# A change to a kernel

A Trainium2 kernel in raw Bass for eight cores. Each change is traced through the code before it is run; then its result is given, and at the end why.

## The inputs

From the reference program:

~~~python
D_MODEL = 2048
BATCH = 1
SEQ = 256
DEPTH = 1
MEM_LEN = 256
EPS = 1e-6
SGU_HEADS = 8
SGU_DIM = 128
SGU_CHUNK = 128
SGU_WIDTH = SGU_HEADS * SGU_DIM
DIFF_HEADS = 8
DIFF_QK_DIM = 64
DIFF_V_DIM = 128
DIFF_WIDTH = DIFF_HEADS * DIFF_V_DIM
DIFF_QK_WIDTH = DIFF_HEADS * 2 * DIFF_QK_DIM
Q_BLOCK = 128
MIX_WIDTH = SGU_WIDTH + DIFF_WIDTH
IN_WIDTH = 2 * SGU_WIDTH + 2 * DIFF_QK_WIDTH + DIFF_WIDTH
REL_BUCKETS = 32
REL_MAX_DIST = 128
CROSS_HEADS = 4
CROSS_HEAD_DIM = D_MODEL // CROSS_HEADS
PEER_HEADS = 8
PEER_NKEYS = 128
PEER_N_EXPERTS = PEER_NKEYS * PEER_NKEYS
PEER_QDIM = 256
PEER_HALF = PEER_QDIM // 2
PEER_TOPK = 16
PEER_CHUNK = 128
kernel_name = "hybrid_sgu_diffattn_peer_layer"
~~~

The reference program's inputs, by name, type and shape, before any split over the cores:

~~~text
x: float32 [1, 256, 2048]
mem: float32 [1, 256, 2048]
norm_mix_g: float32 [1, 2048]
w_in: float32 [1, 2048, 5120]
sgu_norm_g: float32 [1, 8, 128]
sgu_w: float32 [1, 8, 128, 128]
sgu_b: float32 [1, 8, 128]
q_norm_g: float32 [1, 64]
k_norm_g: float32 [1, 64]
lambda_q1: float32 [1, 64]
lambda_k1: float32 [1, 64]
lambda_q2: float32 [1, 64]
lambda_k2: float32 [1, 64]
diff_subln_g: float32 [1, 128]
rel_bias: float32 [32, 8]
w_out: float32 [1, 2048, 2048]
norm_cross_g: float32 [1, 2048]
norm_mem_g: float32 [1, 2048]
w_cq: float32 [1, 2048, 2048]
w_ckv: float32 [1, 2048, 4096]
cq_norm_g: float32 [1, 512]
ck_norm_g: float32 [1, 512]
w_co: float32 [1, 2048, 2048]
norm_ffn_g: float32 [1, 2048]
peer_wq: float32 [1, 2048, 2048]
peer_keys: float32 [1, 8, 2, 128, 128]
peer_u: float32 [1, 16384, 2048]
peer_v: float32 [1, 16384, 2048]
~~~

## The kernel

This version passes the check below. Parts that the changes do not touch are left out, as marked.

~~~python
from contextlib import ExitStack
import concourse.bass as bass
from concourse import mybir
ALU = mybir.AluOpType
ACT = mybir.ActivationFunctionType
AX = mybir.AxisListType
F32 = mybir.dt.float32
F32R = mybir.dt.float32r
U32 = mybir.dt.uint32
P = 128
CORES = 8
D = 2048
KC = D // P
TOK = 256
OWN = TOK // CORES
NB = 512
PAIR = 2
UNITS = KC // PAIR
EPS = 1e-6
DIFF_H, DIFF_D, DIFF_V = 8, 64, 128
SGU_H, SGU_D = 8, 128
CROSS_H, CROSS_D = 4, 512
PH, NK, TOPK = 8, 128, 16
LAM_INIT = 0.2
NEG = -1.0e30
LOW = -3.0e38
SPAN = 160
BUCKETS = 32
RAW = 20
NH = 3
LEAD = NH - 1
SLOTS = 9
ULEAD = 6
ULEAD_LAST = 2
EARLY = 8
ROUNDS = 2
AFTER = 34
PICKS = ROUNDS * TOPK
SEGMENTS = ("k0 k0", "k1 q0 q1 k1 q0 q1", "v0 v1 v0 v1", "u0 u1 u0 u1", "d0 d1 c0 d0 c0 d1",
# ... lines 40 to 44 left out
        _r = _next.get(_b, 0)
        _next[_b] = _r + 1
        STEPS.append(None if _b == "pause" else (_b, _r))
SCHEDULE = [unit for unit in STEPS if unit]
AT = {unit: g for g, unit in enumerate(SCHEDULE)}
END = {unit[0]: g for g, unit in enumerate(STEPS) if unit and unit[1] == UNITS - 1}
K0_LATE = 4
ORDER = sorted(END, key=lambda b: END[b] + K0_LATE * (b == "k0"))
NUM = {name: n for n, name in enumerate(ORDER)}
OWN_BLOCKS = [b for b in ORDER if b[0] in "qudoxywp"]
TURN = {name: n for n, name in enumerate(OWN_BLOCKS)}
SOURCE = {"u": ("w_in", 0), "v": ("w_in", 2), "q": ("w_in", 4), "k": ("w_in", 6), "d": ("w_in", 8),
          "c": ("w_ckv", 0), "y": ("w_ckv", 4), "o": ("w_out", 0), "x": ("w_cq", 0), "w": ("w_co", 0), "p": ("peer_wq", 0)}
BANK, BEFORE = {}, {}
# ... lines 59 to 63 left out
WIDE = 2
STREAM = [(b, r) for b, r in SCHEDULE if r % WIDE == 0]
PLACE = {(b, r + j): WIDE * i + j for i, (b, r) in enumerate(STREAM) for j in range(WIDE)}
SPLIT = "kcv"
SPLITS = []
# ... lines 69 to 73 left out
NTH_SPLIT = {key: n for n, key in enumerate(SPLITS)}
SPLIT_UNITS = [(b, r) for kind, b, r in SPLITS if kind == "w"]
NTH_UNIT = {unit: n for n, unit in enumerate(SPLIT_UNITS)}
# ... lines 77 to 80 left out
G_MIX, G_MEM, G_CROSS, G_FFN = 0, 16, 32, 48
CQG, CKG, QG, KG, SUBG, SGG, MASK, SGB, WS, LAMB = 64, 68, 72, 73, 74, 75, 83, 115, 371, 627
SMALL = 883
class Steps:
    def __init__(self, eng, sem):
        self.eng, self.sem, self.n = eng, sem, 0
    def done(self, ins):
        ins.then_inc(self.sem, 1)
        self.n += 1
        return self.n
    def settle(self):
        self.eng.wait_ge(self.sem, self.n)
    def run(self, ins):
        self.done(ins)
        self.settle()
def hybrid_layer(nc, x_rows, x_own, mem, small, onehot, rel_bias, w_in, w_ckv, w_out, w_cq, w_co, peer_wq,
# ... lines 97 to 99 left out
    with ctx:
        def sb(name, shape, dt=F32):
            return ctx.enter_context(nc.sbuf_tensor(name, shape, dt))
        def sem(name):
            return ctx.enter_context(nc.semaphore(name))
        with nc.sbuf_tensor("hn_hi", [P, KC, TOK], F32R) as hn_hi, nc.sbuf_tensor("hn_lo", [P, KC, TOK], F32R) as hn_lo:
            pass
        place = sb("place", [P, 2 * KC * TOK])
        second = sb("second", [P, 6144])
        kd = second[:, 0:2048].rearrange("p (m c) -> p m c", m=2)
        v = second[:, 2048:3072]
        qz = second[:, 3072:4096].rearrange("p (h c) -> p h c", c=P)
        kT = second[:, 4096:6144].rearrange("p (h k) -> p h k", k=TOK)
        squares, v_squares = second[:, 4096:6144], second[:, 0:1024]
        mem_squares = second[:, 0:2048].rearrange("p (k c) -> p k c", c=P)
        k_m = second[:, 0:2048].rearrange("p (b m c) -> p b m c", b=2, m=2)
        kT_m = second[:, 2048:6144].rearrange("p (k m) -> p k m", m=TOK)
        seen = second[:, 2048:6144].rearrange("p (k n) -> p k n", n=DIFF_H * OWN)
        with nc.sbuf_tensor("w_lo", [P, RAW, PAIR * NB], F32R) as w_lo:
            pass
        raw = sb("raw", [P, RAW, PAIR * NB])
        with nc.sbuf_tensor("w_hi", [P, NH, PAIR * NB], F32R) as w_hi:
            pass
        third = sb("third", [P, NH * PAIR * NB])
        natural = sb("natural", [P, 2 * D])
        rows_of = natural[:].rearrange("p (k m c) -> p k m c", m=2, c=P)
        x4 = natural[:, 0:D]
        keysT = natural[:, D:2 * D].rearrange("p (a k) -> p a k", k=NK)
        vd = sb("vd", [P, 2, 1024])
        slots = [a[:, n * D:(n + 1) * D] for a, many in ((place, 4), (second, 3), (third, 1)) for n in range(many)]
        slots.append(vd[:].rearrange("p m c -> p (m c)"))
        copies = vd[:].rearrange("p m c -> p (m c)").rearrange("p (k c) -> p k c", c=P)
        y = sb("y", [P, 2, NB])
        bias = sb("bias", [P, 4, 2, P])
        logit = sb("logit", [P, 4, TOK])
        aT = sb("aT", [P, 2, DIFF_H, OWN])
        h, hg, stat = (sb(n, [P, KC, OWN]) for n in ("h", "hg", "stat"))
        sqo = sb("sqo", [P, KC, OWN])
        eights = sb("eights", [P, 4, 8, OWN])
        qT, qsq, mixed, uT = (eights[:, n] for n in range(4))
        pq = eights[:, 0].rearrange("p (g c) t -> p g c t", c=2)
        smalls = sb("smalls", [P, SMALL])
        relb = sb("relb", [BUCKETS + 1, DIFF_H])
        hot, toep = vd[0:BUCKETS + 1, 0, 0:2 * SPAN], vd[0:DIFF_H, 1, 0:2 * SPAN]
        ident, ones_d, ones_v, ones_c, ones_h = (sb(n, [P, P]) for n in ("ident", "ones_d", "ones_v", "ones_c", "ones_h"))
        sel = sb("sel", [P, 2 * OWN])
        four = sb("four", [P, OWN])
        iota = sb("iota", [P, TOPK])
        rsx, rsm = sb("rsx", [P, 2]), sb("rsm", [P, 2])
        rso = sb("rso", [P, 3, OWN])
        tmp = sb("tmp", [P, 96])
        ssk, ssv, css = tmp[:, 0:32].rearrange("p (m g) -> p m g", m=2), tmp[:, 32:40], tmp[:, 40:48]
        gqk, cgk, subs, lam, coef_c = tmp[:, 48:49], tmp[:, 49:53], tmp[:, 53:54], tmp[:, 54:58], tmp[:, 58:59]
        mx, sm, mss, ssx = tmp[:, 60:64], tmp[:, 64:68], tmp[:, 68:70], tmp[:, 70:72]
        rq = sb("rq", [P, 8 * OWN])
        att = rq[:, 4 * OWN:].rearrange("p (c t) -> p c t", t=OWN)
        cross = vd[:, 0]
        qc, qc2, cq = (cross[:, n * P:(n + 1) * P].rearrange("p (c t) -> p c t", t=OWN) for n in range(3))
        cp, pT = cross[0:OWN, 3 * P:5 * P], cross[:, 5 * P:6 * P].rearrange("p (m t) -> p m t", t=2 * OWN)
        ctx_g = [a.rearrange("p (k t) -> p k t", t=2 * OWN) for a in (vd[:, 1], second[:, 2048:3072])]
        cst = sb("cst", [OWN, 4])
        eps = sb("eps", [P, 1])
        pick = bias[:].rearrange("p a b c -> p (a b c)")
        sc = pick[:, 0:256].rearrange("p (c k) -> p c k", c=2)
        sc_left = pick[:, 256:512].rearrange("p (c k) -> p c k", c=2)
        top = pick[:, 512:544].rearrange("p (c k) -> p c k", c=2)
# ... lines 166 to 170 left out
        cand = logit[:].rearrange("p a b -> p (a b)")[:, 0:256]
        cand_left = logit[:].rearrange("p a b -> p (a b)")[:, 256:512]
        same = logit[:].rearrange("p a b -> p (a b)")[:, 512:768].rearrange("p (k a) -> p k a", a=TOPK)
        index_f, index = sb("index_f", [P, PICKS]), sb("index", [P, PICKS], U32)
        gate, act_u, gsum = sb("gate", [P, PICKS]), sb("act_u", [P, PICKS]), sb("gsum", [P, 4])
        picked = sb("picked", [P, 4, OWN])
        res = raw[:, 0, 0:NB]
        ps = [ctx.enter_context(nc.psum_tensor(f"ps{i}", [P, NB], F32)) for i in range(8)]
        raw_in = [sem(f"raw_in{s}") for s in range(RAW // WIDE)]
        hi_done, lo_done, used, evac = sem("hi_done"), sem("lo_done"), sem("used"), sem("evac")
        turned, turn_read = sem("turned"), sem("turn_read")
        gain_in = sem("gain_in")
        small_in, own_in, keys_in = sem("small_in"), sem("own_in"), sem("keys_in")
        x_in, early_in = [sem(f"x_in{j}") for j in range(5)], [sem(f"early_in{j}") for j in range(WIDE)]
        mem_in = [sem(f"mem_in{j}") for j in range(2)]
        x_turned, mem_turned = sem("x_turned"), sem("mem_turned")
        consts, sels, ident_in = sem("consts"), sem("sels"), sem("ident_in")
        dve_step, act_step, pool_step = sem("dve_step"), sem("act_step"), sem("pool_step")
        x_sums, own_sums, own_mean = sem("x_sums"), sem("own_sums"), sem("own_mean")
        x_mean, x_norm = sem("x_mean"), sem("x_norm")
        mem_norm = sem("mem_norm")
        own_gained = sem("own_gained")
        hot_in, toep_ps, toep_sb, toep_out, bias_in = sem("hot_in"), sem("toep_ps"), sem("toep_sb"), sem("toep_out"), sem("bias_in")
        lam_sum, lam_exp = sem("lam_sum"), sem("lam_exp")
        k_squared, k_ready, k_turned, k_out = sem("k_squared"), sem("k_ready"), sem("k_turned"), sem("k_out")
        q_squared, q_mean, q_ready = sem("q_squared"), sem("q_mean"), sem("q_ready")
# ... lines 197 to 207 left out
        x_root, k_sum, k_root, q_root, v_sum, v_root, mem_root, o_root, c_root, xq_root = (
            sem(n) for n in ("x_root", "k_sum", "k_root", "q_root", "v_sum", "v_root", "mem_root", "o_root", "c_root", "xq_root"))
# ... lines 210 to 217 left out
        toep_rows = nc.dram_tensor("toep_rows", [DIFF_H, 2 * SPAN], F32, kind="Internal").ap()
        def each_unit(stream, end, side):
            for g, unit in enumerate(STEPS + [None] * AFTER):
                if unit:
                    stream(*unit)
                for name in ORDER:
                    if 0 <= g - END[name] - 1 < AFTER:
                        side(name, g - END[name] - 1)
                if unit and unit[1] == UNITS - 1:
                    end(unit[0])
        LAST_HN = max(AT[b, UNITS - 1] for b in ORDER if b[0] in "kv")
        MEM_FROM = AT["d1", 3]
        HN_UNITS = BY_STEP[LAST_HN]
        def split_ahead(name, r):
            g = AT[name, r]
            n = min(BY_STEP[g] + LEAD, HN_UNITS if g < MEM_FROM else len(SPLIT_UNITS))
            return NTH_SPLIT[("w", *SPLIT_UNITS[n - 1])]
# ... lines 235 to 241 left out
        DOTS = {("p1", 10 + 2 * n): n for n in range(EARLY - 1)} | {("p3", 3): EARLY - 1}
        GELUS = {(b, r + 1): n for (b, r), n in DOTS.items()}
        turn_of = {g: i for i, g in enumerate(gathers)}
        def landed(eng, b, r):
            i = PLACE[b, r] // WIDE
            if i == 0:
                eng.wait_ge(early_in[r], 16)
                return
            eng.wait_ge(raw_in[i % (RAW // WIDE)], 16 * (i // (RAW // WIDE) + (i % (RAW // WIDE) > 0)))
        def seen_bank(n):
            return ps[(5, 6, 0, 1)[n % 4]]
        def turned_bank(kind, r):
            return ps[r % 4 if kind == "x" else 5 + r % 2]
        block = ctx.enter_context(nc.Block())
        @block.sync
        def _(sp):
            sp.dma_start(smalls[:, 0:KC], small[:, 0:KC]).then_inc(gain_in, 16)
            for i, (b, r) in enumerate(STREAM):
                if i >= RAW // WIDE:
                    b0, r0 = STREAM[i - RAW // WIDE]
                    sp.wait_ge(used, AT[b0, r0 + WIDE - 1] + 1)
                name, first = SOURCE[b[0]]
                at = PLACE[b, r] % RAW
                if i == 0:
                    for j in range(WIDE):
                        sp.dma_start(natural[:, 512 * j:512 * (j + 1)], x_rows[0][:, 512 * j:512 * (j + 1)]).then_inc(x_in[j], 16)
                        sp.dma_start(raw[:, at + j], sources[name][first * UNITS // WIDE][:, j]).then_inc(early_in[j], 16)
                    continue
                if b == "k0":
                    j = r // WIDE
                    sp.dma_start(natural[:, 1024 * j:1024 * (j + 1)], x_rows[j]).then_inc(x_in[j + 1], 16)
                sp.dma_start(raw[:, at:at + WIDE], sources[name][((first + int(b[1])) * UNITS + r) // WIDE]).then_inc(raw_in[i % (RAW // WIDE)], 16)
                if (b, r) == ("k0", 2):
                    sp.dma_start(smalls[:, KC:], small[:, KC:]).then_inc(small_in, 16)
                if (b, r) == ("k0", 4):
                    sp.dma_start(h[:], x_own).then_inc(own_in, 16)
                if (b, r) == ("w0", 6):
                    sp.wait_ge(x_ctx, CROSS_H)
                    sp.dma_start(keysT, keys).then_inc(keys_in, 16)
            sp.wait_ge(res_out, 1)
            sp.dma_start(out, res).then_inc(finished, 16)
            sp.wait_ge(finished, 16)
        @block.gpsimd
        def _(pool):
            g = Steps(pool, pool_step)
            g.run(pool.memset(relb[:], NEG))
            pool.dma_start(relb[0:BUCKETS], rel_bias).then_inc(hot_in, 16)
            pool.dma_start(hot, onehot).then_inc(hot_in, 16)
            g.run(pool.memset(ident[:], 0.0))
            pool.affine_select(out=ident[:], in_=ident[:], compare_op=ALU.not_equal, fill=1.0, base=0,
# ... lines 292 to 294 left out
            for c in range(2):
                rows = slice(64 * c, 64 * c + 64)
                g.run(pool.memset(ones_h[rows, rows], 1.0 / DIFF_D))
            g.run(pool.iota(iota[:], pattern=[[1, TOPK]], base=0, channel_multiplier=0, allow_small_or_imprecise_dtypes=True))
            g.run(pool.memset(coef_c, 1.0))
            pool.memset(qz.rearrange("p h c -> p (h c)"), 0.0).then_inc(consts, 1)
            for j in range(4):
                part = slice(1024 * min(j, 1), 1024 * min(j, 1) + 1024)
                x_ = natural[:, 1024 * j:1024 * (j + 1)]
                pool.wait_ge(x_in[j + 1], 16)
                if j == 0:
                    pool.wait_ge(x_in[0], 16)
                g.run(pool.tensor_tensor(squares[:, part], x_, x_, ALU.mult))
                if j:
                    pool.tensor_tensor(squares[:, 0:1024], squares[:, 0:1024], squares[:, 1024:2048], ALU.add).then_inc(x_sums, 1)
                    pool.wait_ge(x_sums, j)
            pool.wait_ge(own_in, 16)
            g.run(pool.tensor_tensor(sqo[:], h[:], h[:], ALU.mult))
            g.run(pool.tensor_tensor(sqo[:, 0:8], sqo[:, 0:8], sqo[:, 8:16], ALU.add))
            g.run(pool.tensor_tensor(sqo[:, 0:4], sqo[:, 0:4], sqo[:, 4:8], ALU.add))
            g.run(pool.tensor_tensor(sqo[:, 0:2], sqo[:, 0:2], sqo[:, 2:4], ALU.add))
            pool.tensor_tensor(sqo[:, 0], sqo[:, 0], sqo[:, 1], ALU.add).then_inc(own_sums, 1)
            pool.wait_ge(toep_sb, 1)
            pool.dma_start(toep_rows, toep).then_inc(toep_out, 16)
            pool.wait_ge(toep_out, 16)
            for a in range(4):
                for s in range(2):
                    pool.dma_start(bias[OWN * a:OWN * (a + 1), :, s],
                                   bass.AP(tensor=toep_rows.tensor, offset=(a // 2) * 2 * SPAN + s * SPAN,
                                           ap=[[1, OWN], [4 * SPAN, 4], [1, P]])).then_inc(bias_in, 16)
            pool.wait_ge(evac, NUM["k1"] + 1)
            pool.wait_ge(x_mean, 1)
            for m in range(2):
                pool.tensor_tensor(squares[:, m * 1024:(m + 1) * 1024], kd[:, m], kd[:, m], ALU.mult).then_inc(k_squared, 1)
            pool.wait_ge(evac, NUM["v1"] + 1)
            pool.wait_ge(k_turned, 2)
            pool.tensor_tensor(v_squares, v, v, ALU.mult).then_inc(v_squared, 1)
            for j in range(2):
                pool.wait_ge(seen_ps, 4 * (j + 1))
                pool.dma_start(natural[:, D * j:D * (j + 1)], mem[j]).then_inc(mem_in[j], 16)
            def squares_of(n, cleared):
                for b in range(4):
                    c = slice(4 * b, 4 * b + 4)
                    pool.wait_ge(h_added[n], b + 1)
                    if b == 0:
                        pool.wait_ge(*cleared)
                    g.run(pool.tensor_tensor(sqo[:, c], h[:, c], h[:, c], ALU.mult))
                    if b:
                        g.run(pool.tensor_tensor(sqo[:, 0:4], sqo[:, 0:4], sqo[:, c], ALU.add))
                g.run(pool.tensor_tensor(sqo[:, 0:2], sqo[:, 0:2], sqo[:, 2:4], ALU.add))
                pool.tensor_tensor(sqo[:, 0], sqo[:, 0], sqo[:, 1], ALU.add).then_inc(h_sums[n], 1)
            squares_of(0, (own_mean, 1))
            squares_of(1, (h_mean[0], 1))
            pool.wait_ge(used, AT["y3", UNITS - 1] + 1)
            for i, (kind, n) in enumerate(gathers):
                pool.wait_ge(indexed, n // TOPK + 1)
                if i == SLOTS - 1:
                    pool.wait_ge(x4_out, 4)
                if i >= SLOTS:
                    before, m = gathers[i - SLOTS]
                    pool.wait_ge(dotted if before == "u" else summed, m + 1)
                pool.indirect_dma_start(out=slots[i % SLOTS], out_offset=None, in_=peer_u if kind == "u" else peer_v,
                                        in_offset=bass.IndirectOffsetOnAxis(ap=index[:, n:n + 1], axis=0)).then_inc(rows_in[i % SLOTS], 16)
        @block.scalar
        def _(act):
            st = Steps(act, act_step)
            nxt = [0]
            def hi_up_to(last):
                while nxt[0] <= last:
                    kind, b, r = SPLITS[nxt[0]]
                    if kind == "w":
                        landed(act, b, r)
                        n = NTH_UNIT[b, r]
                        if n >= NH:
                            act.wait_ge(used, AT[SPLIT_UNITS[n - NH]] + 1)
                        act.activation(w_hi[:, n % NH], raw[:, PLACE[b, r] % RAW], ACT.Copy).then_inc(hi_done, 1)
                    else:
                        if nxt[0] == 0:
                            act.wait_ge(gain_in, 16)
                        if kind == "m" and r == 0:
                            act.wait_ge(used, LAST_HN + 1)
                        act.wait_ge(x_turned if kind == "x" else mem_turned, r + 1)
                        gain = G_MIX if kind == "x" else G_MEM
                        for c in range(PAIR):
                            k = PAIR * r + c
                            ins = act.activation(hn_hi[:, k], turned_bank(kind, r)[:, c * TOK:(c + 1) * TOK], ACT.Copy, scale=smalls[:, gain + k:gain + k + 1])
                        ins.then_inc(hi_done, 1)
                    nxt[0] += 1
            def stream(name, r):
                hi_up_to(split_ahead(name, r))
                if name == "c0" and r in (2, 3):
                    m = r - 2
                    if m == 0:
                        act.wait_ge(v_sum, 1)
                        act.wait_ge(k_turned, 4)
                        act.wait_ge(mem_in[0], 16)
                        act.wait_ge(mem_in[1], 16)
                    st.run(act.activation(mem_squares, rows_of[:, :, m], ACT.Square, accum_out=mss[:, m:m + 1]))
                if name == "c0" and r == 4:
                    root(rsm[:], mss, 1.0 / D).then_inc(mem_root, 1)
            def copy_out(name):
                kind, b = name[0], int(name[1])
                bank = BANK[name]
                act.wait_ge(used, AT[name, UNITS - 1] + 1)
                if name in TURN:
                    if TURN[name] >= 2:
                        act.wait_ge(turned, TURN[name] - 1)
                    cols = P if kind == "d" else NB
                    act.activation(y[:, TURN[name] % 2, 0:cols], ps[bank][:, 0:cols], ACT.Copy).then_inc(evac, 1)
                elif kind == "v":
                    act.activation(v[:, b * NB:(b + 1) * NB], ps[bank][:], ACT.Gelu, scale=rsx[:, 0:1]).then_inc(evac, 1)
                else:
                    if name == "c0":
                        act.wait_ge(mem_norm, 1)
                    for m in range(2):
                        to, rs = (k_m[:, b % 2, m], rsm) if kind == "c" else (kd[:, m, b * NB:(b + 1) * NB], rsx)
                        ins = act.activation(to, ps[bank + m][:], ACT.Copy, scale=rs[:, m:m + 1])
                    ins.then_inc(evac, 1)
            def end(name):
                if name != "k0":
                    copy_out(name)
            def side(name, r):
                kind, b = name[0], int(name[1])
                if name == "k0":
                    if r == 0:
                        act.wait_ge(x_mean, 1)
                        root(rsx[:], ssx, 1.0 / D).then_inc(x_root, 1)
                    if r == 4:
                        act.wait_ge(own_mean, 1)
                        root(rso[:, 0], ps[7][:, 32:32 + OWN]).then_inc(x_root, 1)
                    if r == K0_LATE - 1:
                        act.wait_ge(x_norm, 1)
                        copy_out("k0")
                    if r == 2:
                        act.wait_ge(toep_ps, 1)
                        act.activation(toep, ps[4][0:DIFF_H, 0:2 * SPAN], ACT.Copy).then_inc(toep_sb, 1)
                if name == "k1" and r in (12, 14):
                    m = (r - 12) // 2
                    for a in range(2):
                        act.wait_ge(k_turned, 2 * m + a + 1)
                        act.activation(kT[:, 4 * a:4 * a + 4, m * P:(m + 1) * P], ps[5 + a][:].rearrange("p (h k) -> p h k", h=4),
                                       ACT.Copy).then_inc(k_out, 1)
                if name == "k1" and r == 6:
                    act.wait_ge(k_sum, 2)
                    root(ssk, ssk, 1.0 / DIFF_D).then_inc(k_root, 1)
                if name == "q1" and r == 6:
                    act.wait_ge(q_mean, 1)
                    root(rq[:], ps[7][:, 0:8 * OWN]).then_inc(q_root, 1)
                if name == "v1" and r == 5:
                    act.wait_ge(v_sum, 1)
                    root(ssv, ssv, 1.0 / SGU_D).then_inc(v_root, 1)
                if name == "q1" and r == 17:
                    act.wait_ge(lam_sum, 2)
# ... lines 448 to 467 left out
                if name == "d1":
                    if r == 2:
                        act.wait_ge(d_turned, 2)
                        act.activation(qsq.rearrange("p h t -> p (h t)"), qT.rearrange("p h t -> p (h t)"), ACT.Square).then_inc(o_squared, 1)
                    if r == 3:
                        act.wait_ge(o_mean, 1)
                        root(rq[:], ps[7][:, 0:8 * OWN]).then_inc(o_root, 1)
                if kind == "c" and r == 1:
                    act.wait_ge(c_sums, 2 * b + 2)
                    root(css[:, 2 * b:2 * b + 2], css[:, 2 * b:2 * b + 2], 1.0 / CROSS_D).then_inc(c_root, 1)
                if kind == "c" and r == 6:
                    act.wait_ge(c_turned, 2 * b + 1)
                    act.activation(kT_m[:, 4 * b:4 * b + 2].rearrange("p a m -> p (a m)"), ps[5][:], ACT.Copy).then_inc(c_out_a, 1)
                if name in ("o3", "w3") and r == 7:
                    i = 0 if kind == "o" else 1
                    act.wait_ge(h_mean[i], 1)
                    root(rso[:, 1 + i], ps[7][:, 96:96 + OWN]).then_inc(h_root[i], 1)
                if kind == "x" and r == 6:
                    act.wait_ge(xq_mean, b + 1)
                    root(rq[:, 0:OWN], ps[7][:, 64:64 + OWN]).then_inc(xq_root, 1)
                if kind == "x":
                    if r == 8:
                        act.wait_ge(x_max, b + 1)
                        act.activation(cp, ps[6][0:OWN, 0:TOK], ACT.Exp, bias=cst[:, 0:1], accum_out=cst[:, 1:2]).then_inc(x_exp, 1)
                    if r == 11:
                        act.wait_ge(x_pT, b + 1)
# ... lines 494 to 498 left out
                if name == "p1" and r in (5, 6, 7, 8):
                    n = r - 5
                    act.wait_ge(x4_ps, n + 1)
                    act.activation(x4[:, n * NB:(n + 1) * NB], ps[n % 2][:], ACT.Copy).then_inc(x4_out, 1)
                if name in ("p1", "p3") and r == 4:
                    act.wait_ge(sub_ps, 8 * (b // 2 + 1))
# ... lines 505 to 509 left out
                if (name, r) in (("p1", 6), ("p3", 5)):
                    R = b // 2
                    act.wait_ge(gate_in, R + 1)
                    act.activation(gate[:, R * TOPK:(R + 1) * TOPK], gate[:, R * TOPK:(R + 1) * TOPK], ACT.Exp,
                                   accum_out=gsum[:, R:R + 1]).then_inc(gate_exp, 1)
            def gelu(n):
                act.wait_ge(dotted, n + 1)
                act.activation(act_u[:, n:n + 1], act_u[:, n:n + 1], ACT.Gelu).then_inc(gelued, 1)
            def root(dst, mean, scale=1.0):
                return act.activation(dst, mean, ACT.Sqrt, bias=eps[:, 0:1], scale=scale)
            hi_up_to(NTH_SPLIT["w", "k0", LEAD - 1])
            each_unit(stream, end, side)
            for n in range(EARLY, PICKS):
                gelu(n)
        @block.vector
        def _(dve):
            st = Steps(dve, dve_step)
            TT, TS, STT = dve.tensor_tensor, dve.tensor_scalar, dve.scalar_tensor_tensor
            nxt = [0]
            def lo_up_to(last):
                while nxt[0] <= last:
                    kind, b, r = SPLITS[nxt[0]]
                    dve.wait_ge(hi_done, nxt[0] + 1)
                    if kind == "w":
                        at = PLACE[b, r] % RAW
                        TT(w_lo[:, at], raw[:, at], w_hi[:, NTH_UNIT[b, r] % NH].bitcast(F32), ALU.subtract).then_inc(lo_done, 1)
                    else:
                        gain = G_MIX if kind == "x" else G_MEM
# ... lines 538 to 542 left out
                    nxt[0] += 1
            def stream(name, r):
                lo_up_to(split_ahead(name, r))
                if name == "c0" and r == 5:
                    dve.wait_ge(mem_root, 1)
                    inverse(rsm[:]).then_inc(mem_norm, 1)
                if name == "k0":
                    start(r)
            junk = logit[:].rearrange("p (b a) m -> p b (a m)", b=2)
            def spread(a, n):
                return a.unsqueeze(2).to_broadcast([P, a.shape[1], n])
            def over(a, n):
                return a.unsqueeze(1).to_broadcast([P, n, a.shape[1]])
            def turned_in(name):
                dve.wait_ge(turned, TURN[name] + 1)
                return ps[4][:, 0:P].rearrange("p (c t) -> p c t", t=OWN)
            def inverse(a):
                return dve.reciprocal(a, a)
            def start(r):
                if r == 3:
                    dve.wait_ge(consts, 1)
                    for c in range(2):
                        TT(sel[:, c * OWN:(c + 1) * OWN], ident[:, 2 * c * OWN:(2 * c + 1) * OWN],
                           ident[:, (2 * c + 1) * OWN:(2 * c + 2) * OWN], ALU.add).then_inc(sels, 1)
                    dve.wait_ge(sels, 2)
                    TT(four[:], sel[:, 0:OWN], sel[:, OWN:2 * OWN], ALU.add).then_inc(sels, 1)
                if r == 4:
                    dve.wait_ge(small_in, 16)
                    st.run(TS(gqk, smalls[:, QG:QG + 1], smalls[:, KG:KG + 1], DIFF_D ** -0.5, ALU.mult, ALU.mult))
                    st.done(TS(subs, smalls[:, SUBG:SUBG + 1], 1.0 - LAM_INIT, None, ALU.mult))
                    st.run(TT(cgk, smalls[:, CQG:CQG + 4], smalls[:, CKG:CKG + 4], ALU.mult))
                    st.run(TS(cgk, cgk, CROSS_D ** -0.5, None, ALU.mult))
                if r == 6:
                    ws = smalls[:, WS:WS + SGU_H * OWN].rearrange("p (h t) -> p h t", t=OWN)
                    st.run(TT(ws, ws, over(smalls[:, MASK:MASK + OWN], SGU_H), ALU.mult))
                    for c in range(2):
                        a = smalls[:, LAMB + 128 * c:LAMB + 128 * c + 64]
                        dve.tensor_tensor_reduce(a, a, smalls[:, LAMB + 128 * c + 64:LAMB + 128 * c + 128], 1.0, 0.0, ALU.mult, ALU.add,
                                                 lam[:, c:c + 1]).then_inc(lam_sum, 1)
                if r == 7:
                    dve.wait_ge(own_in, 16)
                    TT(hg[:], h[:], spread(smalls[:, G_MIX:G_MIX + KC], OWN), ALU.mult).then_inc(own_gained, 1)
            def residual(name, i, gain):
                b = int(name[1])
                c = slice(4 * b, 4 * b + 4)
                both = turned_in(name)
                if i == 0 and b == 0:
                    dve.wait_ge(own_sums, 1)
                TT(h[:, c], both, h[:, c], ALU.add).then_inc(h_added[i], 1)
                dve.wait_ge(h_added[i], b + 1)
                TT(hg[:, c], h[:, c], spread(smalls[:, gain + 4 * b:gain + 4 * b + 4], OWN), ALU.mult).then_inc(h_gained[i], 1)
            def top8(n, vals, left, top_, idx):
                part = slice(8 * n, 8 * n + 8)
                st.run(dve.max(top_[:, part], vals))
                st.done(dve.max_index(idx[:, part], top_[:, part], vals))
                if n == 0:
                    st.run(dve.match_replace(left, top_[:, part], vals, LOW))
# ... lines 600 to 632 left out
            def dot(n):
                i = turn_of["u", n]
                if n == 0:
                    dve.wait_ge(x4_out, 4)
                dve.wait_ge(rows_in[i % SLOTS], 16 * (i // SLOTS + 1))
                row = slots[i % SLOTS]
                dve.tensor_tensor_reduce(row, row, x4, 1.0, 0.0, ALU.mult, ALU.add, act_u[:, n:n + 1]).then_inc(dotted, 1)
            def side(name, r):
                kind, b = name[0], int(name[1])
                if name == "k0":
                    if r == 0:
                        dve.wait_ge(x_sums, 3)
                        dve.tensor_reduce(ssx, squares[:, 0:1024].rearrange("p (k m c) -> p m k c", m=2, c=P), AX.XY, ALU.add).then_inc(x_mean, 1)
                    if r == 1:
                        dve.wait_ge(x_root, 1)
                        inverse(rsx[:]).then_inc(x_norm, 1)
                    if r == 5:
                        dve.wait_ge(x_root, 2)
                        st.run(inverse(rso[:, 0]))
                if name == "k1" and r in (3, 5):
                    m = (r - 3) // 2
                    dve.wait_ge(k_squared, m + 1)
                    dve.tensor_reduce(ssk[:, m], squares[:, m * 1024:(m + 1) * 1024].rearrange("p (g d) -> p g d", d=DIFF_D), AX.X, ALU.add).then_inc(k_sum, 1)
                if name == "k1" and r in (7, 8):
                    m = r - 7
# ... lines 658 to 660 left out
                    k_ = kd[:, m].rearrange("p (g d) -> p g d", d=DIFF_D)
                    TT(k_, k_, spread(ssk[:, m], DIFF_D), ALU.mult).then_inc(k_ready, 1)
                if kind == "q" and r == 2:
                    q_ = qT[:, 4 * b:4 * b + 4]
                    TT(q_, turned_in(name), over(rso[:, 0], 4), ALU.mult).then_inc(turn_read, 1)
                if name == "q1" and r == 3:
                    dve.wait_ge(turn_read, 2)
# ... lines 668 to 676 left out
                if name == "v1" and r == 4:
                    dve.wait_ge(v_squared, 1)
                    dve.tensor_reduce(ssv, v_squares.rearrange("p (g d) -> p g d", d=SGU_D), AX.X, ALU.add).then_inc(v_sum, 1)
                if name == "v1" and r == 6:
                    dve.wait_ge(v_root, 1)
                    st.run(inverse(ssv))
                    v_ = v.rearrange("p (g d) -> p g d", d=SGU_D)
                    TT(v_, v_, spread(ssv, SGU_D), ALU.mult).then_inc(v_ready, 1)
                if name == "v1" and r == 8:
                    dve.wait_ge(gating_ps, 1)
                    st.run(TT(mixed, ps[7][:, 0:8 * OWN].rearrange("p (h t) -> p h t", t=OWN), spread(smalls[:, SGG:SGG + SGU_H], OWN), ALU.mult))
                    st.run(TT(mixed, mixed, smalls[:, SGB:SGB + SGU_H * OWN].rearrange("p (h t) -> p h t", t=OWN), ALU.add))
                if name == "q1" and r in (15, 16):
# ... lines 690 to 695 left out
                    if a == 1:
                        dve.tensor_reduce(mx, logit[:], AX.X, ALU.max, negate=True).then_inc(logit_max, 1)
                if kind == "u" and r == 2:
                    u_ = uT[:, 4 * b:4 * b + 4]
                    TT(u_, turned_in(name), over(rso[:, 0], 4), ALU.mult).then_inc(u_scaled, 1)
                if name == "q1" and r in (24, 26, 28, 30):
                    dve.wait_ge(seen_ps, r - 24 + 2)
# ... lines 703 to 716 left out
                if name == "q1" and r == 19:
                    dve.wait_ge(probs, 1)
                    st.run(dve.reciprocal(sm, sm))
                    st.run(TS(sm, sm, coef_c, None, ALU.mult))
                    TT(logit[:], logit[:], spread(sm, TOK), ALU.mult).then_inc(weights, 1)
                if name == "u1":
                    if r == 3:
# ... lines 724 to 748 left out
                if kind in "ow":
# ... lines 750 to 753 left out
                    if b == 3 and r == 8:
                        dve.wait_ge(h_root[i], 1)
                        inverse(rso[:, 1 + i]).then_inc(h_norm[i], 1)
                if kind == "x":
                    if r == 3:
# ... lines 759 to 790 left out
                if kind == "p":
                    R = b // 2
# ... lines 793 to 810 left out
            def coefficients(n):
                dve.wait_ge(gelued, n + 1)
                if n >= 4:
                    dve.wait_ge(summed, n - 3)
                TS(picked[:, n % 4], four[:], act_u[:, n:n + 1], gate[:, n:n + 1], ALU.mult, ALU.mult).then_inc(spread_out, 1)
# ... lines 816 to 826 left out
            def turn_rows(kind, r):
                for c in range(PAIR):
                    k = PAIR * r + c
                    if kind == "x":
                        pe.wait_ge(x_in[k // 2 if k < 4 else k // 4 + 1], 16)
                    else:
                        pe.wait_ge(mem_in[k // 8], 16)
                    for m in range(2):
                        at = c * TOK + m * P
                        ins = pe.transpose(turned_bank(kind, r)[:, at:at + P], rows_of[:, k, m], ident[:])
                ins.then_inc(x_turned if kind == "x" else mem_turned, 1)
            def stream(name, r):
                kind, b = name[0], int(name[1])
                bank, u = BANK[name], AT[name, r]
                if r == 0 and BEFORE[name]:
                    pe.wait_ge(evac, NUM[BEFORE[name]] + 1)
                if name == "q0" and r == 0:
                    pe.wait_ge(own_gained, 1)
                if name == "c0" and r == 0:
                    pe.wait_ge(seen_out_a, 4)
                    pe.wait_ge(seen_out_d, 4)
                if kind == "d":
                    pe.wait_ge(seen_out_d if r % 2 else seen_out_a, r // 2 + 1)
                if name == "o0" and r in (0, 4):
                    pe.wait_ge(gated if r == 0 else o_ready, 1)
                if name in ("x0", "p0") and r % 2 == 0:
                    pe.wait_ge(h_gained[0 if kind == "x" else 1], r // 2 + 1)
                if name == "w0" and r % 2 == 0:
                    pe.wait_ge(att_sum, r // 2 + 1)
                if kind == "y" and r in (0, 4):
                    pe.wait_ge(x_ctx_g, b // 2 * 2 + r // 4 + 1)
                i = PLACE[name, r]
                if kind in SPLIT:
                    pe.wait_ge(lo_done, NTH_SPLIT["w", name, r] + 1)
                else:
                    landed(pe, name, r)
                for kk in range(PAIR):
                    k = PAIR * r + kk
                    if kind in SPLIT:
                        wh, wl = (a[:, n, kk * NB:(kk + 1) * NB] for a, n in ((w_hi, NTH_UNIT[name, r] % NH), (w_lo, i % RAW)))
                        for m in range(1 if kind == "v" else 2):
                            o, sh, sl = ps[bank + m][:], hn_hi[:, k, m * P:(m + 1) * P], hn_lo[:, k, m * P:(m + 1) * P]
                            pe.matmul(o, sh, wh, start=(k == 0), stop=False)
                            pe.matmul(o, sh, wl, start=False, stop=False)
                            ins = pe.matmul(o, sl, wh, start=False, stop=(k == KC - 1))
                    elif kind == "d":
                        for n in range(4):
                            head = 4 * b + n
                            ins = pe.matmul(ps[bank][OWN * n:OWN * (n + 1), 0:P], seen[:, k, head * OWN:(head + 1) * OWN],
                                            raw[:, i % RAW, kk * NB + n * P:kk * NB + (n + 1) * P], start=(k == 0), stop=(k == KC - 1))
                    else:
                        q = slice(OWN * (k % 4), OWN * (k % 4 + 1))
                        if kind == "y":
                            s = ctx_g[b // 2][:, k, OWN * (b % 2):OWN * (b % 2 + 1)]
                        else:
                            s = (stat if kind in "ow" else hg)[:, k]
                        ins = pe.matmul(ps[bank][q], s, raw[:, i % RAW, kk * NB:(kk + 1) * NB], start=(k < 4), stop=(k >= KC - 4))
                ins.then_inc(used, 1)
                if name in ("k0", "c0") and r + 2 < UNITS:
                    turn_rows("x" if kind == "k" else "m", r + 2)
                if u == MEM_FROM:
                    for n in range(2):
                        turn_rows("m", n)
            def turn_free(a):
                name = OWN_BLOCKS[a - 1]
                kind, b = name[0], int(name[1])
                pe.wait_ge(*{"q": (turn_read, b + 1), "u": (u_scaled, b + 1), "d": (d_turned, b + 1), "o": (h_added[0], b + 1), "w": (h_added[1], b + 1),
                             "x": (xq_squared, b + 1), "y": (att_sum, b + 1), "p": (pq_ready, 2 * b + 2)}[kind])
# ... lines 895 to 1051 left out
def kernel(**inputs):
# ... lines 1053 to 1056 left out
    def projection(w):
        return np.ascontiguousarray(w.reshape(UNITS // WIDE, WIDE, PAIR, P, w.shape[1] // NB, NB).transpose(4, 0, 3, 1, 2, 5).reshape(
            -1, P, WIDE, PAIR * NB))
    def columns(g):
        return g.reshape(-1, P).T
    def transposed(x):
        return x.T.reshape(KC, P, -1).transpose(1, 0, 2)
    def by_chunk(x):
        return x.reshape(2, P, KC, P).transpose(1, 2, 0, 3).reshape(P, -1)
    def pieces(x, many):
        return np.ascontiguousarray(by_chunk(x).reshape(P, many, -1).transpose(1, 0, 2))
# ... lines 1068 to 1075 left out
    def on_all(v):
        return np.broadcast_to(v.reshape(1, -1), (P, v.size))
    maps = []
    for core in range(CORES):
# ... lines 1080 to 1087 left out
        small = np.concatenate([
            columns(a["norm_mix_g"][0]), columns(a["norm_mem_g"][0]), columns(a["norm_cross_g"][0]), columns(a["norm_ffn_g"][0]),
            columns(a["cq_norm_g"][0]), columns(a["ck_norm_g"][0]), columns(np.tile(a["q_norm_g"][0], 2)), columns(np.tile(a["k_norm_g"][0], 2)),
# ... lines 1091 to 1098 left out
    args = {k[3:]: nc.dram_tensor(k, v.shape, mybir.dt.from_np(v.dtype), kind="ExternalInput").ap() for k, v in maps[0].items()}
    out = nc.dram_tensor("out", (P, NB), F32, kind="ExternalOutput").ap()
# ... lines 1101 to 1105 left out
~~~

## The check

Each version is built for the chip and then run in the instruction-level simulator with its race detector on. The run must end, and the outputs must be finite and agree with the reference within bounds. A version can fail by a data race, a semaphore race, a deadlock, NaN or inf, wrong values, a read of memory that it has not written, or a refusal by the build. The simulator fills memory that was never written with NaN and refuses most reads of bytes that still belong to an earlier tile. The race detector takes semaphore waits and drains, with what follows from them, as order. Queue order serves between TensorE's matmuls and transposes, except in the row-tile case below; on another engine it does not order a compute instruction's write after an earlier compute instruction's read, whatever the distance. It also counts as data races, when nothing orders them, two engines on one PSUM bank and 32-partition quadrant, reads included; two matmuls from different row tiles of one tiling mode into one bank and quadrant; and two Pool instructions in which different Q7 cores both read or both write the same 16 partitions, the cores being counted from each operand's start partition. A wait on an engine's compute instruction covers its earlier compute instructions. Most reads of SBUF or PSUM bytes last written under another tensor's name are refused, padding included.

## Change 1, to the kernel above

~~~diff
--- before.py
+++ after.py
@@ -26,10 +26,10 @@
 LOW = -3.0e38
 SPAN = 160
 BUCKETS = 32
-RAW = 20
+RAW = 22
 NH = 3
 LEAD = NH - 1
-SLOTS = 9
+SLOTS = 11
 ULEAD = 6
 ULEAD_LAST = 2
 EARLY = 8
@@ -48,7 +48,7 @@
 SCHEDULE = [unit for unit in STEPS if unit]
 AT = {unit: g for g, unit in enumerate(SCHEDULE)}
 END = {unit[0]: g for g, unit in enumerate(STEPS) if unit and unit[1] == UNITS - 1}
-K0_LATE = 4
+K0_LATE = 9
 ORDER = sorted(END, key=lambda b: END[b] + K0_LATE * (b == "k0"))
 NUM = {name: n for n, name in enumerate(ORDER)}
 OWN_BLOCKS = [b for b in ORDER if b[0] in "qudoxywp"]
@@ -111,6 +111,7 @@
         qz = second[:, 3072:4096].rearrange("p (h c) -> p h c", c=P)
         kT = second[:, 4096:6144].rearrange("p (h k) -> p h k", k=TOK)
         squares, v_squares = second[:, 4096:6144], second[:, 0:1024]
+        x_squares = squares.rearrange("p (k c) -> p k c", c=P)
         mem_squares = second[:, 0:2048].rearrange("p (k c) -> p k c", c=P)
         k_m = second[:, 0:2048].rearrange("p (b m c) -> p b m c", b=2, m=2)
         kT_m = second[:, 2048:6144].rearrange("p (k m) -> p k m", m=TOK)
@@ -125,10 +126,11 @@
         rows_of = natural[:].rearrange("p (k m c) -> p k m c", m=2, c=P)
         x4 = natural[:, 0:D]
         keysT = natural[:, D:2 * D].rearrange("p (a k) -> p a k", k=NK)
-        vd = sb("vd", [P, 2, 1024])
-        slots = [a[:, n * D:(n + 1) * D] for a, many in ((place, 4), (second, 3), (third, 1)) for n in range(many)]
-        slots.append(vd[:].rearrange("p m c -> p (m c)"))
-        copies = vd[:].rearrange("p m c -> p (m c)").rearrange("p (k c) -> p k c", c=P)
+        spare = [t % (RAW // WIDE) for t in range(len(STREAM) - RAW // WIDE, len(STREAM) - 8)]
+        slots = [a[:, n * D:(n + 1) * D] for a, which in ((place, range(4)), (second, (1, 2)), (third, (0,))) for n in which]
+        slots += [raw[:, WIDE * n:WIDE * (n + 1)].rearrange("p s c -> p (s c)") for n in spare]
+        slots.append(second[:, 0:D])
+        copies = second[:, 0:D].rearrange("p (k c) -> p k c", c=P)
         y = sb("y", [P, 2, NB])
         bias = sb("bias", [P, 4, 2, P])
         logit = sb("logit", [P, 4, TOK])
@@ -140,7 +142,8 @@
         pq = eights[:, 0].rearrange("p (g c) t -> p g c t", c=2)
         smalls = sb("smalls", [P, SMALL])
         relb = sb("relb", [BUCKETS + 1, DIFF_H])
-        hot, toep = vd[0:BUCKETS + 1, 0, 0:2 * SPAN], vd[0:DIFF_H, 1, 0:2 * SPAN]
+        flat = logit[:].rearrange("p a b -> p (a b)")
+        hot, toep = flat[0:BUCKETS + 1, 0:2 * SPAN], flat[0:DIFF_H, 2 * SPAN:4 * SPAN]
         ident, ones_d, ones_v, ones_c, ones_h = (sb(n, [P, P]) for n in ("ident", "ones_d", "ones_v", "ones_c", "ones_h"))
         sel = sb("sel", [P, 2 * OWN])
         four = sb("four", [P, OWN])
@@ -153,10 +156,10 @@
         mx, sm, mss, ssx = tmp[:, 60:64], tmp[:, 64:68], tmp[:, 68:70], tmp[:, 70:72]
         rq = sb("rq", [P, 8 * OWN])
         att = rq[:, 4 * OWN:].rearrange("p (c t) -> p c t", t=OWN)
-        cross = vd[:, 0]
+        cross = bias[:].rearrange("p a b c -> p (a b c)")
         qc, qc2, cq = (cross[:, n * P:(n + 1) * P].rearrange("p (c t) -> p c t", t=OWN) for n in range(3))
         cp, pT = cross[0:OWN, 3 * P:5 * P], cross[:, 5 * P:6 * P].rearrange("p (m t) -> p m t", t=2 * OWN)
-        ctx_g = [a.rearrange("p (k t) -> p k t", t=2 * OWN) for a in (vd[:, 1], second[:, 2048:3072])]
+        ctx_g = [a.rearrange("p (k t) -> p k t", t=2 * OWN) for a in (flat, second[:, 2048:3072])]
         cst = sb("cst", [OWN, 4])
         eps = sb("eps", [P, 1])
         pick = bias[:].rearrange("p a b c -> p (a b c)")
@@ -174,7 +177,7 @@
         index_f, index = sb("index_f", [P, PICKS]), sb("index", [P, PICKS], U32)
         gate, act_u, gsum = sb("gate", [P, PICKS]), sb("act_u", [P, PICKS]), sb("gsum", [P, 4])
         picked = sb("picked", [P, 4, OWN])
-        res = raw[:, 0, 0:NB]
+        res = y[:, 0]
         ps = [ctx.enter_context(nc.psum_tensor(f"ps{i}", [P, NB], F32)) for i in range(8)]
         raw_in = [sem(f"raw_in{s}") for s in range(RAW // WIDE)]
         hi_done, lo_done, used, evac = sem("hi_done"), sem("lo_done"), sem("used"), sem("evac")
@@ -186,8 +189,8 @@
         x_turned, mem_turned = sem("x_turned"), sem("mem_turned")
         consts, sels, ident_in = sem("consts"), sem("sels"), sem("ident_in")
         dve_step, act_step, pool_step = sem("dve_step"), sem("act_step"), sem("pool_step")
-        x_sums, own_sums, own_mean = sem("x_sums"), sem("own_sums"), sem("own_mean")
-        x_mean, x_norm = sem("x_mean"), sem("x_norm")
+        own_sums, own_mean = sem("own_sums"), sem("own_mean")
+        x_norm, own_root = sem("x_norm"), sem("own_root")
         mem_norm = sem("mem_norm")
         own_gained = sem("own_gained")
         hot_in, toep_ps, toep_sb, toep_out, bias_in = sem("hot_in"), sem("toep_ps"), sem("toep_sb"), sem("toep_out"), sem("bias_in")
@@ -298,16 +301,6 @@
             g.run(pool.iota(iota[:], pattern=[[1, TOPK]], base=0, channel_multiplier=0, allow_small_or_imprecise_dtypes=True))
             g.run(pool.memset(coef_c, 1.0))
             pool.memset(qz.rearrange("p h c -> p (h c)"), 0.0).then_inc(consts, 1)
-            for j in range(4):
-                part = slice(1024 * min(j, 1), 1024 * min(j, 1) + 1024)
-                x_ = natural[:, 1024 * j:1024 * (j + 1)]
-                pool.wait_ge(x_in[j + 1], 16)
-                if j == 0:
-                    pool.wait_ge(x_in[0], 16)
-                g.run(pool.tensor_tensor(squares[:, part], x_, x_, ALU.mult))
-                if j:
-                    pool.tensor_tensor(squares[:, 0:1024], squares[:, 0:1024], squares[:, 1024:2048], ALU.add).then_inc(x_sums, 1)
-                    pool.wait_ge(x_sums, j)
             pool.wait_ge(own_in, 16)
             g.run(pool.tensor_tensor(sqo[:], h[:], h[:], ALU.mult))
             g.run(pool.tensor_tensor(sqo[:, 0:8], sqo[:, 0:8], sqo[:, 8:16], ALU.add))
@@ -323,7 +316,7 @@
                                    bass.AP(tensor=toep_rows.tensor, offset=(a // 2) * 2 * SPAN + s * SPAN,
                                            ap=[[1, OWN], [4 * SPAN, 4], [1, P]])).then_inc(bias_in, 16)
             pool.wait_ge(evac, NUM["k1"] + 1)
-            pool.wait_ge(x_mean, 1)
+            pool.wait_ge(x_root, 1)
             for m in range(2):
                 pool.tensor_tensor(squares[:, m * 1024:(m + 1) * 1024], kd[:, m], kd[:, m], ALU.mult).then_inc(k_squared, 1)
             pool.wait_ge(evac, NUM["v1"] + 1)
@@ -345,7 +338,7 @@
                 pool.tensor_tensor(sqo[:, 0], sqo[:, 0], sqo[:, 1], ALU.add).then_inc(h_sums[n], 1)
             squares_of(0, (own_mean, 1))
             squares_of(1, (h_mean[0], 1))
-            pool.wait_ge(used, AT["y3", UNITS - 1] + 1)
+            pool.wait_ge(used, AT["p1", UNITS - 1] + 1)
             for i, (kind, n) in enumerate(gathers):
                 pool.wait_ge(indexed, n // TOPK + 1)
                 if i == SLOTS - 1:
@@ -382,6 +375,13 @@
                     nxt[0] += 1
             def stream(name, r):
                 hi_up_to(split_ahead(name, r))
+                if name == "q0" and r in (1, 2):
+                    for j in range(5):
+                        act.wait_ge(x_in[j], 16)
+                    st.run(act.activation(x_squares, rows_of[:, :, r - 1], ACT.Square, accum_out=ssx[:, r - 1:r]))
+                if name == "q0" and r == 3:
+                    act.wait_ge(consts, 1)
+                    root(rsx[:], ssx, 1.0 / D).then_inc(x_root, 1)
                 if name == "c0" and r in (2, 3):
                     m = r - 2
                     if m == 0:
@@ -416,12 +416,9 @@
             def side(name, r):
                 kind, b = name[0], int(name[1])
                 if name == "k0":
-                    if r == 0:
-                        act.wait_ge(x_mean, 1)
-                        root(rsx[:], ssx, 1.0 / D).then_inc(x_root, 1)
-                    if r == 4:
+                    if r == K0_LATE:
                         act.wait_ge(own_mean, 1)
-                        root(rso[:, 0], ps[7][:, 32:32 + OWN]).then_inc(x_root, 1)
+                        root(rso[:, 0], ps[7][:, 32:32 + OWN]).then_inc(own_root, 1)
                     if r == K0_LATE - 1:
                         act.wait_ge(x_norm, 1)
                         copy_out("k0")
@@ -517,6 +514,8 @@
                 act.activation(act_u[:, n:n + 1], act_u[:, n:n + 1], ACT.Gelu).then_inc(gelued, 1)
             def root(dst, mean, scale=1.0):
                 return act.activation(dst, mean, ACT.Sqrt, bias=eps[:, 0:1], scale=scale)
+            act.wait_ge(gain_in, 16)
+            st.run(act.activation(tmp[:, 88:89], smalls[:, 0:1], ACT.Copy))
             hi_up_to(NTH_SPLIT["w", "k0", LEAD - 1])
             each_unit(stream, end, side)
             for n in range(EARLY, PICKS):
@@ -546,8 +545,14 @@
                 if name == "c0" and r == 5:
                     dve.wait_ge(mem_root, 1)
                     inverse(rsm[:]).then_inc(mem_norm, 1)
-                if name == "k0":
+                if name == "k0" and r == 7:
+                    dve.wait_ge(own_in, 16)
+                    TT(hg[:], h[:], spread(smalls[:, G_MIX:G_MIX + KC], OWN), ALU.mult).then_inc(own_gained, 1)
+                if name == "q0":
                     start(r)
+                if name == "q0" and r == 3:
+                    dve.wait_ge(x_root, 1)
+                    inverse(rsx[:]).then_inc(x_norm, 1)
             junk = logit[:].rearrange("p (b a) m -> p b (a m)", b=2)
             def spread(a, n):
                 return a.unsqueeze(2).to_broadcast([P, a.shape[1], n])
@@ -559,29 +564,26 @@
             def inverse(a):
                 return dve.reciprocal(a, a)
             def start(r):
-                if r == 3:
+                if r == 1:
                     dve.wait_ge(consts, 1)
                     for c in range(2):
                         TT(sel[:, c * OWN:(c + 1) * OWN], ident[:, 2 * c * OWN:(2 * c + 1) * OWN],
                            ident[:, (2 * c + 1) * OWN:(2 * c + 2) * OWN], ALU.add).then_inc(sels, 1)
                     dve.wait_ge(sels, 2)
                     TT(four[:], sel[:, 0:OWN], sel[:, OWN:2 * OWN], ALU.add).then_inc(sels, 1)
-                if r == 4:
+                if r == 2:
                     dve.wait_ge(small_in, 16)
                     st.run(TS(gqk, smalls[:, QG:QG + 1], smalls[:, KG:KG + 1], DIFF_D ** -0.5, ALU.mult, ALU.mult))
                     st.done(TS(subs, smalls[:, SUBG:SUBG + 1], 1.0 - LAM_INIT, None, ALU.mult))
                     st.run(TT(cgk, smalls[:, CQG:CQG + 4], smalls[:, CKG:CKG + 4], ALU.mult))
                     st.run(TS(cgk, cgk, CROSS_D ** -0.5, None, ALU.mult))
-                if r == 6:
+                if r == 4:
                     ws = smalls[:, WS:WS + SGU_H * OWN].rearrange("p (h t) -> p h t", t=OWN)
                     st.run(TT(ws, ws, over(smalls[:, MASK:MASK + OWN], SGU_H), ALU.mult))
                     for c in range(2):
                         a = smalls[:, LAMB + 128 * c:LAMB + 128 * c + 64]
                         dve.tensor_tensor_reduce(a, a, smalls[:, LAMB + 128 * c + 64:LAMB + 128 * c + 128], 1.0, 0.0, ALU.mult, ALU.add,
                                                  lam[:, c:c + 1]).then_inc(lam_sum, 1)
-                if r == 7:
-                    dve.wait_ge(own_in, 16)
-                    TT(hg[:], h[:], spread(smalls[:, G_MIX:G_MIX + KC], OWN), ALU.mult).then_inc(own_gained, 1)
             def residual(name, i, gain):
                 b = int(name[1])
                 c = slice(4 * b, 4 * b + 4)
@@ -640,14 +642,8 @@
             def side(name, r):
                 kind, b = name[0], int(name[1])
                 if name == "k0":
-                    if r == 0:
-                        dve.wait_ge(x_sums, 3)
-                        dve.tensor_reduce(ssx, squares[:, 0:1024].rearrange("p (k m c) -> p m k c", m=2, c=P), AX.XY, ALU.add).then_inc(x_mean, 1)
-                    if r == 1:
-                        dve.wait_ge(x_root, 1)
-                        inverse(rsx[:]).then_inc(x_norm, 1)
-                    if r == 5:
-                        dve.wait_ge(x_root, 2)
+                    if r == K0_LATE + 1:
+                        dve.wait_ge(own_root, 1)
                         st.run(inverse(rso[:, 0]))
                 if name == "k1" and r in (3, 5):
                     m = (r - 3) // 2
~~~

### Trace

1. Inventory, in diff order.
- `RAW` 20→22, `SLOTS` 9→11, `K0_LATE` 4→9.
- New view `x_squares` of `squares` (second 4096:6144).
- `vd` is removed. Gather slots are 4 in `place`, 2 in `second`, 1 in `third`, the `spare` ones in `raw`, and second[0:D]; `copies` moves to second[0:D].
- `hot`/`toep` move to `logit`, `cross` to `bias`, `ctx_g[0]` to `logit`, `res` to y[:,0].
- `x_sums` and `x_mean` go; `own_root` is added.
- Pool loses the x squares, waits on `x_root`, and starts gathers after p1.
- ACT squares x at q0 r 1, 2 and takes the root at r 3; the own root moves to k0 side 9; a first small Copy writes tmp[88].
- DVE: `hg` stays at k0 r 7, `start` moves to q0 r 1, 2, 4, `rsx` inverse goes to q0 r 3, `rso` inverse to side 10.

2. Space. `raw` is [P,22,1024] fp32, 2×4096 = 8192 bytes more per partition. `vd` [P,2,1024] was 8192 bytes. The net is 0. `w_lo` uses the same `RAW`, so its extent still equals that of `raw`.

3. Ring arithmetic. There are 11 double slots. `landed` for i=0 uses `early_in`; i=11 waits raw_in[0] ≥ 16, its first increment there; i=12 waits raw_in[1] ≥ 32, its second. The sync queue waits `used` for STREAM[i-11], the last user of the slot. Consistent.

4. Does a spare raw slot still hold weights? With S = len(STREAM), `spare` is S-11, S-10, S-9 modulo 11: three slots, and 4+2+1+3+1 = 11 = `SLOTS`. The last eight items are 16 units, the size of p2 and p3, and land in the other eight slots. `pool.wait_ge(used, AT["p1", UNITS - 1] + 1)` covers the PE reads of the spare three if p2 and p3 end the stream. The segment tail is left out, but `DOTS` at p1 side 10 onward and p3 side 3 agree. Each view is [P,2048] under the name `raw`, overwritten by the gather before `dot` reads it.

5. Slot 10 overlaps `copies`. It is first filled at i=10, and `if i == SLOTS - 1: pool.wait_ge(x4_out, 4)` puts that after ACT copied x4 from the PE products of `copies`. Slots 1 and 2 of `second` hold ctx_g[1], read by y2 and y3, which precede p1. The lines writing `copies` are left out; k_m belongs to the c blocks, well before.

6. When does ACT reach the x root relative to the k0 copy? Lines 40-44 are left out. `MEM_FROM = AT["d1", 3]`, placed just before c0 in "d0 d1 c0 d0 c0 d1", points to runs of four units per word. Then k0 is g 0-7, k1 0-3 is 8-11, q0 0-3 is 12-15, q1 0-3 is 16-19, k1 4-7 is 20-23. ACT squares at g=13 and 14, roots at 15; DVE inverts at 15. The k0 copy is side r=8, g=16. `act.wait_ge(x_norm, 1)` therefore follows the ACT root in program order. A unit-by-unit interleave would put q0 r 3 at g=18 and deadlock, but repeating the word list would then be pointless.

7. Can the later k0 copy starve PE? Through g=16 ACT needs splits up to unit n=13, whose w_hi slot needs `used` for unit 10, value 11. PE finishes k1 0-3 (value 12) without the copy if k1 has its own banks. An old copy at g=11 needed the same 11, so k1 could not have waited on k0 then either. `ORDER`: k0 at 7+9=16 precedes k1 at 23, so `evac` counts keep k0 first.

8. ACT operands. rows_of[:,:,m] is [P,16,128], `x_squares` is [P,16,128], and the accumulator is one column of `ssx`. All five `x_in` are awaited; DMA fills 0:512 and 512:1024 by x_in[0], x_in[1] and the rest by 2 to 4. Each Square is `st.run`, hence complete before the next instruction. The root reads `eps` behind `consts`, the Pool's last setup increment. `gain_in` is awaited before the small Copy.

9. Pool writes k squares over `squares`: is the ACT write finished? `pool.wait_ge(x_root, 1)` covers the settled Squares. The same wait precedes the `mem` DMA into `natural`, so the ACT reads of x are covered too. `x_root` has one increment left; the own root uses `own_root`, waited at 1.

10. `hg` at k0 r 7 no longer follows a `small_in` wait. Columns 0:16 of `smalls` come under `gain_in`, not `small_in`. DVE has already waited `hi_done` for x splits, which ACT issues after `gain_in`. `h` is covered by `own_in`. PE needs `own_gained` at g=12, DVE gives it at g=7.

11. `start` parts now fall at g=13, 14 and 24. The first visible consumers are q1 sides after g=31 and the v1 gating. `rso` is inverted at g=18 and read at q0 side 2, about g=30. An early PE wait on `sels` could sit in left-out lines; own_mean needs `sqo` and presumably ones_d.

12. `hot` and `toep` in `logit`: columns 0:320 and 320:640 do not overlap. The attention write of `logit` adds `bias`, whose DMA follows `toep_out`, which follows `toep_sb`, which follows `toep_ps`, so the old reads are finished if `bias_in` is waited; that line is left out. `cross` in `bias` is used at x, after attention and before the picks at p. ctx_g[0] in `logit` lives from x to y1; `junk` and `cand` use belongs, as far as visible, to c before it and p after it.

13. `res` = y[:,0] is [P,512]. There are 26 own blocks, so p2 has turn 24 and used y[:,0]; the p2 turning precedes pq and every final dot. The writer of `res` is left out, but it needs the sum of the picks.

14. Weighing. No printed line yields a fault. The riskiest new access is the ACT square of `natural` into second 4096:6144, closed by `pool.wait_ge(x_root, 1)`; the raw slots are closed by the p1 `used` wait. The remaining risk is unseen: unit order, users of `junk`, and PE waits. A pass is forecast.

Verdict before the run: it passes the check (chance of passing: 80 in 100).

### Result

The version passed the check. It also gave the right result on a Trainium2 chip.

## Why change 1 passed

A near version failed with a data race:

~~~text
RaceCondition: Single-core race (core 0)
READ(eps) without proper synchronization with prior op WRITE(eps) which is Pool instruction #15, but this READ is only synchronized with Pool instructions through #10.
Prior Instruction I-346 :  PL Memset wait:S[pool_step]>=6 out=[dt.float32@eps_set:[[1, 128], [1, 1]]] mode=Const constant=897988541  update:S[pool_step]++1
Current Instruction I-829 : ACT Activation wait:S[act_step]>=3 out=[dt.float32@rsx_set:[[2, 128], [1, 2]]] in=[dt.float32@tmp_set+70:[[96, 128], [1, 2]], dt.float32@eps_set:[[1, 128], [1, 1]], 0.00048828125, 0] func=ActivationFunctionType.Sqrt  update:S[x_root]++1
~~~

From that version to this one:

~~~diff
--- before.py
+++ after.py
@@ -381,4 +381,5 @@
                     st.run(act.activation(x_squares, rows_of[:, :, r - 1], ACT.Square, accum_out=ssx[:, r - 1:r]))
                 if name == "q0" and r == 3:
+                    act.wait_ge(consts, 1)
                     root(rsx[:], ssx, 1.0 / D).then_inc(x_root, 1)
                 if name == "c0" and r in (2, 3):
~~~

The easiest place to break was the x root that moved on ACT. `root` reads `eps` as its bias, and Pool writes `eps` with a memset. In the passing kernel ACT got that order through data: `act.wait_ge(x_mean, 1)` followed DVE's wait `dve.wait_ge(x_sums, 3)`, and Pool raised `x_sums` after its setup. The change deletes that chain and lets ACT square x itself, so nothing in the squares depends on Pool.

`act.wait_ge(consts, 1)` restores the order. `consts` is raised by the `qz` memset, Pool's last setup instruction. By the stated check, a wait on an engine's compute instruction covers its earlier compute instructions.

The near version differs only by that line. Its message names the pair: the Pool memset of `eps`, instruction #15, and the ACT Sqrt that writes `rsx` and raises `x_root`. ACT was synchronized only through Pool #10, so whatever order it had gained by other paths stopped short of the memset.

The deciding rule is the overview page's: engines run in parallel and synchronize only through semaphores. The position of the root late in the stream, at q0 r 3, gives no order. Later roots follow this one on ACT, so the one wait serves them too.

The trace in hindsight. The forecast was right. Step 8 decided it with "The root reads `eps` behind `consts`, the Pool's last setup increment", though it did not say that removing `x_sums` and `x_mean` had cut the old order. Step 5 is wrong in one detail: `ctx_g[1]` is `second[:, 2048:3072]`, which lies in slot 1 of `second` alone, so slot 2 holds none of it; its conclusion stands. Steps 6, 7 and 11 rest on a guess of four units per word, inferred from `MEM_FROM` because lines 40 to 44 are left out. The pass settles for the simulator that no deadlock arises between `x_norm` and the k0 copy, and that the unseen waits on `bias_in`, `sels` and the writers of `copies` and `res` suffice. The chip gave the right result too.

To carry over. When a change removes a chain of waits that ran through another engine, list every constant that engine had set up, such as a bias column read by an activation, and check that each reader still waits for its write.
